# A change to a kernel

A Trainium2 kernel in raw Bass. Each change is traced through the code before it is run; then its result is given, and at the end why.

## The inputs

From the reference program:

~~~python
D_MODEL = 1024
BATCH = 1
SEQ = 256
DEPTH = 2
HEAD_DIM = 128
N_MEM_TOK = 256
MEM_HEADS = 4
MEM_W = MEM_HEADS * HEAD_DIM
A_GROUPS = ((128, 1), (512, 4), (2048, 16))
N_A_GROUPS = len(A_GROUPS)
A_HEADS = 8
A_W = A_HEADS * HEAD_DIM
B_Q_HEADS = 8
B_KV_HEADS = 2
B_GROUP = B_Q_HEADS // B_KV_HEADS
B_W = B_Q_HEADS * HEAD_DIM
B_KV_W = B_KV_HEADS * HEAD_DIM
MIX_W = A_W
BRANCH_W = MIX_W + MEM_W
IN_A = 3 * N_A_GROUPS * A_W + MEM_W + BRANCH_W
IN_B = B_W + 2 * B_KV_W + MEM_W + BRANCH_W
ROPE_THETA = 500000.0
ROT_DIM_A = HEAD_DIM // 4
AXIAL_THETA = 10000.0
GRID_W = 64
Q_BLOCK = 128
EPS = 1e-6
N_A = (DEPTH + 1) // 2
N_B = DEPTH // 2
HEAD_DIM_2 = 64
ROPE_THETA_2 = 10000.0
A_KV_HEADS = 2
A_WINDOW = 128
B_HEADS = 4
IDX_HEADS = 4
IDX_DIM = 64
IDX_TOPK_MAX = 256
IDX_W_SCALE = (IDX_HEADS * IDX_DIM) ** -0.5
C_HEADS = 4
C_NOPE = 64
C_ROPE = 32
C_V = 64
C_Q_RANK = 256
C_KV_RANK = 128
A_Q = A_HEADS * HEAD_DIM_2
A_KV = A_KV_HEADS * HEAD_DIM_2
B_KV = HEAD_DIM_2
def setup_inputs(seed=0):
    out = dict(first_inputs(seed))
    for name, value in second_inputs(seed + 1).items():
        if name != "x":
            out[name + "_2"] = value
    return out
def setup_inputs(seed=0):
    import zlib
    import numpy as np
    out = dict(_drawn_inputs(seed))
    spreads = {}
    factors = {'norm_g': 3.528,
     'mem_norm_g': 8.0,
     'mem_qn_g': 8.0,
     'mem_kn_g': 7.062,
     'qn_a': 8.0,
     'kn_a': 8.0,
     'qn_b': 8.0,
     'kn_b': 8.0,
     'attn_sinks_2': 22.945,
     'c_q_norm_g_2': 8.0,
     'c_kv_norm_g_2': 8.0}
    for name, (base, spread) in spreads.items():
        noise = np.random.default_rng([zlib.crc32(name.encode()), seed]).standard_normal(out[name].shape)
        drawn = base * np.exp(spread * noise) if base else spread * noise
        out[name] = __import__('jax').numpy.asarray(drawn.astype(out[name].dtype))
    for name, factor in factors.items():
        out[name] = (out[name] * factor).astype(out[name].dtype)
    return out
~~~

## The kernel

This version passes the check below. Parts that the changes do not touch are left out, as marked.

~~~python
TOK, D, P = 256, 1024, 128
BIG = 1e30
MARK = -3e38
def constants():
    import numpy as np
    f = np.float32
    parts, cols, at = ([], []), {}, [0, 0]
    def put(name, a, n=0):
        a = np.ascontiguousarray(a, dtype=f).reshape(P, -1)
        cols[name] = (at[n], at[n] + a.shape[1])
        at[n] += a.shape[1]
        parts[n].append(a)
# ... lines 13 to 18 left out
    at[1] = keep = at[0]
# ... lines 20 to 50 left out
class Lane:
    def __init__(self, e, sem, done, counted):
        self.e, self.sem, self.done, self.counted = e, sem, done, counted
        self.n, self.passed, self.q, self.cut, self.stop = 0, {}, 0, 0, 0
    def wait_ge(self, *points):
        for point in points:
            if point is not None and self.passed.get(id(point[0]), 0) < point[1]:
                self.passed[id(point[0])] = point[1]
                self.e.wait_ge(*point)
    def did(self, *event):
        self.n += 1
        if event and not self.counted:
            self.done[event] = (self.sem, self.n)
        return self.sem, 1
    def last(self):
        return (self.sem, self.n) if self.n else None
    def follow(self):
        self.wait_ge(self.last())
        return self.e
# ... lines 70 to 77 left out
class BankOf(dict):
    def __init__(self, first):
        self.first = first
    def __missing__(self, event):
        return self.first
class Bank:
    def __init__(self, t):
        self.t, self.free = t, None
def program(nc, t, out, cols, keep):
# ... lines 87 to 93 left out
    MUL, ADD, SUB, MAX = ALU.mult, ALU.add, ALU.subtract, ALU.max
    COPY, EXP, LN, SQUARE = ACT.Copy, ACT.Exp, ACT.Ln, ACT.Square
# ... lines 96 to 109 left out
    def bc(ap, shape):
        return ap.to_broadcast(shape)
# ... lines 112 to 116 left out
    ident = K("ident")
    rows = sb("rows", P, 1568)
    gcol = sb("gcol", P, 48)
    X = sb("X", P, 2, D)
# ... lines 121 to 124 left out
    qT = sb("qT", P, 4, TOK)
    kT = sb("kT", P, 4, TOK)
    S = sb("S", P, 2, 4, TOK)
    PT = sb("PT", P, 2, 2, 4, P)
    Y = sb("Y", P, 2, 1536)
# ... lines 130 to 133 left out
    H2 = arena[:, :].rearrange("p (t c) -> p t c", t=2)
# ... lines 135 to 150 left out
    maskR = sb("maskR", P, 2, TOK, dt=F32R)
# ... lines 152 to 168 left out
    QC, KVC, KF = qkv[0]
    cT = mKT
    yT2 = [sb("yT2H", P, 8, TOK, at=("hTL", 0), dt=F32R), sb("yT2L", P, 8, TOK, at=("T0", 0), dt=F32R)]
    qL = [Y[:, n, 1024:1536].rearrange("p (j n) -> p j n", j=2) for n in range(2)]
    kL = [kT[:, 1:3, :], sb("kL1", P, 2, TOK, at=("qkv1", 9216))]
    maskC = sb("maskC", P, 2, TOK, at=("qkv1", 4096), dt=F32R)
    ALPHA = float((2 * 2) ** 0.25)
    SC = float(P) ** -0.5
    free6 = qkv_set[1][:, :, :, :].rearrange("p a b c -> p (a b c)").rearrange("p (s a n) -> p s a n", s=6, a=2)
    W = free6[:, 1, :, :]
# ... lines 179 to 182 left out
    SG = sb("SG", P, 2, 16)
    gT = sb("gT", 16, TOK)
    GB = free6[:, 2, :, :]
    hid = [sb(f"hid{n}", P, 2, TOK, at=("S", 2048 * n), dt=F32R) for n in range(4)]
# ... lines 187 to 191 left out
    OH = sb("OH", P, 2, 512, at=("qT", 0), dt=F32R)
# ... lines 193 to 196 left out
    def small(n, *name):
        if name not in small_of:
            if small_at[0] + n > 512:
                small_at[0] = 0
            small_of[name] = small_at[0]
            small_at[0] += n
        a = small_of[name]
        return sm[:, a:a + n]
# ... lines 205 to 215 left out
    def R(name):
        a, b = row_at[name]
        return rows[:, a:b]
    def over_rows(ap, n):
        return ap.rearrange("l n -> (l n)").unsqueeze(0).to_broadcast([P, n])
# ... lines 221 to 225 left out
    def slab(name, width, pieces):
        slab_at[name], slab_w[name] = 2 * len(halves), width
        halves.extend(pieces)
    def cols_slab(name, w, a, b):
        v = w[:, a:b].rearrange("(k p) n -> p k n", p=P)
        slab(name, b - a, [(lambda r: r[:, 0:4 * (b - a)].rearrange("p (k n) -> p k n", k=4), [v[:, 4 * h:4 * h + 4, :]]) for h in range(2)])
# ... lines 232 to 237 stand in the diff
    def down_slab(name, e, l):
        v = t["w_down_2"][l, e].rearrange("(k p) n -> p k n", p=P)
        slab(name, 1024, [(lambda r: r[:, :].rearrange("p (k n) -> p k n", k=2), [v])])
    wa, wb = t["w_in_a"][0], t["w_in_b"][0]
    cols_slab("mk0", t["w_mem_kv"][0], 0, 512)
    cols_slab("mv0", t["w_mem_kv"][0], 512, 1024)
    for u, (hb, g) in enumerate(UN):
# ... lines 245 to 251 left out
    for n in OUT_ORDER:
        slab(f"o0{n}", 1024, by_rows(t["w_out"][0], 4 * n))
# ... lines 254 to 259 left out
    for n in OUT_ORDER_1:
        cols_slab(f"g1{n}", wb, 2048 + 512 * n, 2560 + 512 * n)
    for n in OUT_ORDER_1:
        slab(f"o1{n}", 1024, by_rows(t["w_out"][1], 4 * n))
# ... lines 264 to 272 stand in the diff
                down_slab(f"dn{l}{e - 1}", e - 1, l)
        down_slab(f"dn{l}15", 15, l)
    def start(name):
        return slab_at[name]
# ... lines 277 to 282 left out
    for h, (_, srcs) in enumerate(halves):
# ... lines 284 to 299 left out
    w_high, w_low, w_used = sem("w_high"), sem("w_low"), sem("w_used")
# ... lines 301 to 307 left out
    done, bank_of, counted = {}, BankOf(banks[0]), []
    def at(*event):
        return done[event] if counted else done.get(event)
    def landed(q):
        return w_landed[ring_of[q // 2]], 16 * ring_count[q // 2]
    def write(pe, act, dve, pool, sp, branch):
        for b in banks:
            b.free = None
        turn = {"proj": 0, "att": 0}
        def nothing(n):
            pass
        def sp_load(until):
            while sp.q < min(until, len(halves)):
# ... lines 321 to 329 left out
                dst, a = view(ring[i]), 0
# ... lines 331 to 377 left out
        pe_ahead, pe_to, pe_upto = move(pe, pe_step)
        act_ahead, act_to, act_upto = move(act, act_step)
        dve_ahead, dve_to, dve_upto = move(dve, dve_step)
# ... lines 381 to 389 left out
        def to_heads(name, lhs, ready, dst, key=None):
            proj[name] = (lhs, ready, dst, key)
        def pe_proj_step(name, x, w, q):
            lhs, ready, _, _ = proj[name]
# ... lines 394 to 413 left out
        def pe_proj_by_tiles(name, meanwhile):
            lhs, ready, _, _ = proj[name]
# ... lines 416 to 419 left out
            for i in range(2):
# ... lines 421 to 423 left out
                for kk in range(8):
# ... lines 425 to 427 left out
                    pe.wait_ge((w_low, q + kk // 2 + 1), ready(kk, i))
# ... lines 429 to 434 left out
        def act_proj_out(name):
            _, _, dst, key = proj[name]
            for i in range(2):
                act.wait_ge(at("proj", name, i), at("scale", *key) if key else None)
                act.e.activation(dst(i), bank_of["proj", name, i].t[:, 0:slab_w[name]], COPY,
                                 scale=factor(key)[:, i:i + 1] if key else 1.0).then_inc(*act.did("kept", name, i))
        def kept(name):
            return at("kept", name, 1)
        def y_chunks(label, k, n):
# ... lines 444 to 456 stand in the diff
                        pe.wait_ge(b.free)
                        b.free = at("added", label, i, n)
                    mm = mm3(b.t[:, :], [z[:, 0, i * P:(i + 1) * P] for z in lhs], [z[:, 0, n * 512:(n + 1) * 512] for z in w], k == 0, k == steps - 1)
# ... lines 460 to 464 left out
            if k == steps - 1:
                turn["proj"] = 2
        def pe_out_last_two(label, meanwhile):
            q = pe.q
            pe.q += 2
            k = 10 if label[0] == "o" else 6
            y = y_chunks(label, k, 2)
            for i in range(2):
# ... lines 473 to 479 stand in the diff
                            mm.then_inc(w_used, 1)
                        elif d == 1:
                            mm.then_inc(*pe.did("out", label, i, n))
            done["out", label, 1, 1] = (w_used, q + 2)
            turn["proj"] = 2
        def dve_out(label, tiles=range(2)):
            dve.wait_ge((d_x, 16))
            for i in tiles:
                for n in range(2):
                    x = X[:, i, n * 512:(n + 1) * 512]
                    dve.wait_ge(at("out", label, i, n))
                    dve.e.scalar_tensor_tensor(x, x, 1.0, banks[2 * i + n].t[:, :], MUL, ADD).then_inc(*dve.did("added", label, i, n))
        def att_bank(event, free):
            turn["att"] = (turn["att"] + 1) % 4
            b = bank_of[event] = banks[4 + turn["att"]]
            pe.wait_ge(b.free)
            b.free = free
            return b
        def pe_flip(key, src, n, ready, taken="act"):
            for j0 in range(0, n, 2):
# ... lines 500 to 502 left out
                for j in range(j0, j0 + k):
                    for i in range(2):
                        o = b.t[:, (j - j0) * TOK + i * P:(j - j0) * TOK + (i + 1) * P]
                        tr = pe.e.transpose(o, src(i, j), ident)
# ... lines 507 to 513 left out
        def act_flip_high(key, n, dst, gain=None, meanwhile=nothing):
# ... lines 515 to 523 left out
        def dve_flip_low(key, n, dst, gain=None, meanwhile=nothing):
# ... lines 525 to 539 left out
        def dve_root(key, ss, n, scale, eps, r=None):
# ... lines 541 to 546 left out
            dve.follow().scalar_tensor_tensor(r, a, 1.5, y, ADD, MUL).then_inc(*dve.did("scale", *key))
# ... lines 548 to 562 left out
        def act_head_norm(key, buf, ready, free, n=4, rope=True, off=0):
# ... lines 564 to 569 left out
        def dve_head_norm(key, buf, n=4, gain=None, idx=None, half=None, off=0, amid=None):
# ... lines 571 to 576 left out
            dve.follow().tensor_reduce(ss.rearrange("p (t h) -> p t h", t=2), sq.rearrange("p t (h d) -> p t h d", d=P), AX, ADD).then_inc(*dve.did("sum", *key))
# ... lines 578 to 580 left out
            if gain is not None:
# ... lines 582 to 584 left out
                dve.follow().tensor_tensor(v, v, bc(gain.unsqueeze(1).unsqueeze(1), [P, 2, n, P]), MUL).then_inc(*dve.did("heads", *key))
                return
            s = T0[:, :, 0:n * 2 * half].rearrange("p t (h d) -> p t h d", h=n)
            for x in range(2):
                dve.follow().tensor_tensor(
                    s[:, :, :, x * half:(x + 1) * half], v[:, :, :, (1 - x) * half:(2 - x) * half],
                    bc(TS[half][idx][:, :, x * half:(x + 1) * half].unsqueeze(2), [P, 2, n, half]), MUL).then_inc(*dve.did())
            dve_ahead(1)
            dve.follow().tensor_tensor(v, v, bc(TA[:, idx, :, :].unsqueeze(2), [P, 2, n, P]), MUL).then_inc(*dve.did())
            r32 = v[:, :, :, 0:2 * half]
            dve.follow().tensor_tensor(r32, r32, s, ADD).then_inc(*dve.did("heads", *key))
        def dve_tables(idx, c, s, half, gains):
            dve.wait_ge((d_const, 16), (d_rows, 112))
            for n, gname in enumerate(gains):
                g = R(gname)
                dve.follow().tensor_tensor(TA[:, idx + n, :, :], K(c, 2), bc(g.unsqueeze(1), [P, 2, P]), MUL).then_inc(*dve.did())
                for x in range(2):
                    dve.follow().tensor_tensor(
# ... lines 603 to 612 stand in the diff
        def score_bank(u, x):
            n = u.nk * P
            return bank_of["scores", u.name, x].t[:, 0:4 // u.n_banks * n].rearrange("p (h k) -> p h k", k=n)
        def pe_scores(u, taken="exp"):
            n, i, k = u.nk * P, u.i, u.k0 * P
            for x in range(u.n_banks):
                att_bank(("scores", u.name, x), at(taken, u.name, x if u.n_banks == 2 else 1))
            if u.mask is not None:
                pe.wait_ge(at(*u.mask[1]))
                for x in range(u.n_banks):
                    pe.e.matmul(score_bank(u, x), identR[:, :], bc(u.mask[0].unsqueeze(1), [P, 4 // u.n_banks, n]), start=True, stop=False)
            pe.wait_ge(*u.ready)
            each = 4 // u.n_banks
            for s in range(4):
                mm = pe.e.matmul(score_bank(u, s // each)[:, s % each, :], u.qh(s)[:, i * P:(i + 1) * P], u.kh(s)[:, k:k + n],
                                 start=u.mask is None, stop=u.mask is None or s % each == each - 1)
                if s % each == each - 1:
                    mm.then_inc(*pe.did("scores", u.name, s // each))
        def dve_max(u):
            nb, each = small(4, "nb", u.name), 4 // u.n_banks
            for x in range(u.n_banks):
                h = slice(each * x, each * x + each)
                dve.wait_ge(at("scores", u.name, x))
# ... lines 636 to 642 stand in the diff
            n, nb = u.nk * P, small(4, "nb", u.name)
            each = 4 // u.n_banks
            for s in range(4):
                act.wait_ge(at("max", u.name, s // each))
                act.e.activation(u.S[:, s, 0:n], score_bank(u, s // each)[:, s % each, :], EXP, bias=nb[:, s:s + 1], scale=u.scale,
                                 accum_out=u.den[:, s:s + 1]).then_inc(*act.did("exp", u.name, s // 2))
            if u.sink is not None:
                es = small(4, "es", u.name)
                act.wait_ge(at("es", u.name))
                act.e.activation(es, es, EXP).then_inc(*act.did("sink", u.name))
# ... lines 653 to 666 stand in the diff
                b = att_bank(("turn", u.name, kt), at("emit", u.name) if kt == 0 else at("PT", u.name, 1))
                for s in range(4):
                    pe.wait_ge(at("exp", u.name, s // 2))
                    tr = pe.e.transpose(b.t[:, s * P:(s + 1) * P], u.S[:, s, kt * P:(kt + 1) * P], ident)
                tr.then_inc(*pe.did("turn", u.name, kt))
        def act_turn(u):
            for kt in range(u.nk):
                act.wait_ge(at("turn", u.name, kt))
                act.e.activation(u.PT[:, kt, :, :].rearrange("p h q -> p (h q)"), bank_of["turn", u.name, kt].t[:, :], COPY).then_inc(
                    *act.did("PT", u.name, kt))
        def pe_values(u):
            b = bank_of["turn", u.name, 0]
            pe.wait_ge(*u.v_ready)
            for kt in range(u.nk):
                pe.wait_ge(at("PT", u.name, kt))
# ... lines 682 to 687 stand in the diff
                dve.wait_ge(at("values", u.name))
                dve.follow().tensor_tensor(dst, bank_of["turn", u.name, 0].t[:, 0:4 * dv].rearrange("p (h d) -> p h d", h=4),
                                           bc(r.unsqueeze(2), [P, 4, dv]), MUL).then_inc(*dve.did("emit", u.name))
            return emit
        def pe_run(units, between, behind_scores=nothing):
            for n, u in enumerate(units):
                pe_scores(u)
                behind_scores(n)
                if n:
# ... lines 697 to 726 stand in the diff
            n = int(name[2])
            g, o = G[:, :, n * 512:(n + 1) * 512], T0[:, :, 512:1024]
            if step == 0:
                act.wait_ge(*free)
                act.wait_ge(kept(name))
                act.e.activation(o, g, EXP, scale=-1.0).then_inc(*act.did("sigmoid", name, 0))
            else:
# ... lines 734 to 736 left out
                else:
                    act.e.activation(o, o, EXP, scale=-1.0).then_inc(*act.did("sigmoid", name, 2))
# ... lines 739 to 746 left out
        def pe_flip_y(label, a, n, src, *ready):
            for j0 in range(0, n, 2):
                b = att_bank(("yT", label, a + j0), at("yT", label, a + j0))
                pe.wait_ge(*ready)
                for j in range(j0, j0 + 2):
                    for i in range(2):
                        o = b.t[:, (j - j0) * TOK:(j - j0 + 1) * TOK]
                        if label == "o0":
                            o = o.rearrange("p (c r) -> p r c", r=4)[:, 2 * i:2 * i + 2, :]
                            tr = pe.e.transpose(o, src(i, j), ident)
                        else:
                            tr = pe.e.transpose(o[:, i * P:(i + 1) * P], src(i, j), ident)
                tr.then_inc(*pe.did("turned", "yT", label, a + j0))
        def y_columns(label, j0):
            return y_chunks(label, j0, 2), bank_of["yT", label, j0].t[:, :].rearrange("p (j n) -> p j n", j=2)
        def act_flip_y(label, a, n):
            for j0 in range(a, a + n, 2):
                (high, _), o = y_columns(label, j0)
                act.wait_ge(at("turned", "yT", label, j0))
                act.e.activation(high, o, COPY).then_inc(*act.did("high", "yT", label, j0))
        def dve_flip_y(label, a, n):
            for j0 in range(a, a + n, 2):
# ... lines 769 to 791 stand in the diff
        def gate_dst(n):
            return lambda i: G[:, i, n * 512:(n + 1) * 512]
        for n, dst in (("mk0", qkv[1][1]), ("mv0", mV)):
            to_heads(n, mhT, lambda kk, i: at("mhT", 0, kk - kk % 2), lambda i, dst=dst: dst[:, i, :], ("mem", 0))
        for n, dst in (("mk1", qkv[1][1]), ("mv1", mV)):
            to_heads(n, mhT, lambda kk, i: at("mhT", 1, kk - kk % 2), lambda i, dst=dst: dst[:, i, :], ("mem", 1))
        def from_h(name, which, dst):
            to_heads(name, hT, lambda kk, i: at("hT", which, kk - kk % 2), dst, ("x", "AB".index(which)))
# ... lines 800 to 811 left out
        def few(n):
            return mx1[:, n % 4, :], den1[:, n % 4, :]
        def group_emit(hb, g, i):
            def emit(u):
                values = bank_of["turn", u.name, 0].t[:, :]
                dve.wait_ge(at("values", u.name))
                if g < 2 and hb:
                    dve.follow().tensor_tensor(oG[:, g, i, :], values, G[:, i, 512:1024], MUL).then_inc(*dve.did("emit", u.name))
                elif g < 2 or (hb, i) == (0, 1):
                    dve.follow().tensor_copy(oG[:, g, i, :], values).then_inc(*dve.did("emit", u.name))
                else:
                    if hb:
                        dve.wait_ge(at("gate shared", i))
                    dve.follow().tensor_tensor(oG[:, 1, i, :], values, oG[:, 2, i, :], MUL).then_inc(*dve.did("emit", u.name))
                    dve.follow().tensor_tensor(Y[:, i, hb * 512:(hb + 1) * 512], oG[:, 0, i, :], oG[:, 1, i, :], ADD).then_inc(*dve.did("gated", "o0", hb))
            return emit
        def group_units(u):
            hb, g = UN[u]
            v = qkv[u % 2][2]
            return [Unit(("A", u, i), i, 1 if g else 2, lambda s: qT[:, s, :], lambda s: kT[:, s, :],
                         lambda s, kt, i=i: v[:, i if g else kt, s * P:(s + 1) * P], P, SC, (maskR[:, 0, 0:P] if g else maskR[:, i, :], ("mask", u)), mxA[:, g, i, :], denA[:, g, i, :], group_emit(hb, g, i),
# ... lines 833 to 837 left out
        def pair_units():
            return [Unit(("B", j, i), i, 2, lambda s, j=j: (qT, qT2)[j][:, s, :], lambda s, j=j: kT[:, j, :],
                         lambda s, kt, j=j: kvb[:, kt, 256 + j * P:256 + (j + 1) * P], P, SC,
                         None, *few(2 * j + i), dve_normalized(Y[:, i, j * 512:(j + 1) * 512].rearrange("p (h d) -> p h d", h=4), P),
                         [at("qTB", j, 2), at("kTB", 0)], [kept("bkv")]) for j in range(2) for i in range(2)]
        def chunk(buf, off=0):
# ... lines 844 to 885 left out
        def pe_layer_a():
# ... lines 887 to 899 left out
            for u in range(6):
# ... lines 901 to 914 left out
                units = group_units(u)
# ... lines 916 to 936 left out
        def act_layer_a():
# ... lines 938 to 953 left out
            for u in range(6):
# ... lines 955 to 972 left out
                units = group_units(u)
# ... lines 974 to 1005 left out
        def dve_layer_a():
# ... lines 1007 to 1024 left out
            for u in range(6):
# ... lines 1026 to 1029 left out
                    dve.follow().tensor_copy(maskR[:, 0, 0:P], K(f"mA{g}")).then_inc(*dve.did("mask", u))
# ... lines 1031 to 1044 left out
                units = group_units(u)
# ... lines 1046 to 1101 left out
            dve.follow().tensor_tensor(e3, e3, bc(SS.unsqueeze(1), [P, 3, 8]), MUL).then_inc(*dve.did("shares", hb))
# ... lines 1103 to 1142 left out
            dve.follow().tensor_tensor(e3, e3, bc(SS.unsqueeze(1), [P, 3, 4]), MUL).then_inc(*dve.did("shares", 1, i))
# ... lines 1144 to 1195 left out
        def act_layer_b():
# ... lines 1197 to 1253 left out
            units = mem_units(1) + pair_units()
# ... lines 1255 to 1324 left out
        def dve_added(i, key, ready, sums_in=None):
# ... lines 1326 to 1352 left out
        def pe_flip_x(i, name, src, ready):
            for c, j0 in enumerate((0, 4)):
                b = att_bank(("xT", name, i, j0), (first_turned, c + 1) if name == "exit" else at("xT", name, i, j0))
                pe.wait_ge(ready[c])
                for j in range(4):
                    a = (j0 + j) * P
                    tr = pe.e.transpose(b.t[:, j * P:(j + 1) * P], src[:, i, a:a + P] if src is X else src[:, a:a + P], ident)
# ... lines 1360 to 1365 left out
        def dve_flip_x(i, name):
            for j0 in (0, 4):
                dve.wait_ge(at("high", "xT", name, i, j0))
                dve.e.tensor_tensor(hT[1][:, j0:j0 + 4, i * P:(i + 1) * P], bank_of["xT", name, i, j0].t[:, :].rearrange("p (j n) -> p j n", j=4),
                                    hT[0][:, j0:j0 + 4, i * P:(i + 1) * P].bitcast(F32), SUB).then_inc(*dve.did("xT", name, i, j0))
        def act_flip_exit(way):
            for j0 in (0, 4):
                act.wait_ge(at("turned", "xT", "exit", 0, j0))
                act.e.activation(hT[0][:, j0:j0 + 4, 0:P], bank_of["xT", "exit", 0, j0].t[:, :].rearrange("p (j n) -> p j n", j=4),
                                 COPY).then_inc(*act.did("high", "exit", way, j0))
        def dve_flip_exit(way):
            for j0 in (0, 4):
                dve.wait_ge(at("high", "exit", way, j0))
                dve.e.tensor_tensor(hT[1][:, j0:j0 + 4, 0:P], bank_of["xT", "exit", 0, j0].t[:, :].rearrange("p (j n) -> p j n", j=4),
                                    hT[0][:, j0:j0 + 4, 0:P].bitcast(F32), SUB).then_inc(first_turned, 1)
        def dve_rotate(src, dst, n, w, c, s, *name, scratch=T0):
            h = w // 2
            tmp = scratch[:, :, 0:n * w].rearrange("p t (h d) -> p t h d", h=n)
            dve.follow().tensor_tensor(dst, src, bc(K(c, 2).unsqueeze(2), [P, 2, n, w]), MUL).then_inc(*dve.did())
            for x in range(2):
                dve.follow().tensor_tensor(tmp[:, :, :, x * h:(x + 1) * h], src[:, :, :, (1 - x) * h:(2 - x) * h],
                                           bc(K(s, 2)[:, :, x * h:(x + 1) * h].unsqueeze(2), [P, 2, n, h]), MUL).then_inc(*dve.did())
            dve.follow().tensor_tensor(dst, dst, tmp, ADD).then_inc(*dve.did(*name))
        def index_units(l):
# ... lines 1390 to 1419 stand in the diff
                pe_flip_x(0, "exit", X, [(first_normed, 1), (first_normed, 2)])
            second = [at("added", "o1", 1, c) if l == 0 else (second_normed, c + 1) for c in range(2)]
            def second_tile():
                pe_flip_x(1, l, X, second)
                bias = att_bank(("shift", l), at("shift", l))
                pe.wait_ge((d_late, 32))
                for k_ in range(8):
                    mm = pe.e.matmul(bias.t[:, 0:16], gcol[:, 32 + 8 * l + k_:33 + 8 * l + k_].to_broadcast([P, P]), wr[:, k_, :], start=k_ == 0, stop=k_ == 7)
                mm.then_inc(*pe.did("shift product", l))
            turn["proj"] = 2
            pe_proj_by_tiles(f"h{l}0", second_tile)
            pe_upto(f"h{l}1")
            pe_ahead(3)
            for j0, js in ((0, (0, 1)), (2, (2,))):
                b = att_bank(("cT", l, j0), at("cT", l, j0))
                pe.wait_ge(at("latent", l))
                for j in js:
                    for i in range(2):
                        tr = pe.e.transpose(b.t[:, (j - j0) * TOK + i * P:(j - j0) * TOK + (i + 1) * P], H2[:, i, 1476 + j * P:1604 + j * P], ident)
                tr.then_inc(*pe.did("turned", "cT", l, j0))
# ... lines 1440 to 1452 left out
            pe_flip(("qI", l), chunk(HR, 1024), 2, [at("index", l)])
# ... lines 1454 to 1458 left out
            for name, src in (("qL", QC), ("kL", KF)):
                for j0 in (0, 2):
                    b = att_bank((name, l, j0), at(name, l, j0))
                    pe.wait_ge(at("turns", l))
                    for j in (j0, j0 + 1):
                        for i in range(2):
                            o = (j - j0) * TOK + i * P
                            tr = pe.e.transpose(b.t[0:96, o:o + P], src[:, i, 96 * j:96 * j + 96], ident)
# ... lines 1467 to 1497 stand in the diff
                pe_idle(4, banks[2 + i])
                b = banks[i]
                pe.wait_ge(b.free)
# ... lines 1501 to 1505 left out
            pe_idle(12, att_bank(("idle", l, 2), None))
            b = att_bank(("rank", l), at("rank", l))
# ... lines 1508 to 1514 left out
        def flip_one(key, src, *ready):
            b = att_bank((*key, 0), at(*key, 0))
            pe.wait_ge(*ready)
            for i in range(2):
                tr = pe.e.transpose(b.t[:, i * P:(i + 1) * P], src(i), ident)
            tr.then_inc(*pe.did("turned", *key, 0))
        def act_mix_layer(l):
# ... lines 1522 to 1551 left out
            def relu(u):
                n = u.nk * P
                for x in range(u.n_banks):
                    act.wait_ge(at("scores", u.name, x))
                    act.e.activation(u.S[:, 4 // u.n_banks * x:4 // u.n_banks * (x + 1), 0:n], score_bank(u, x), ACT.Relu).then_inc(
# ... lines 1557 to 1561 left out
            for name, dst in (("qL", qL), ("kL", kL)):
                for j0 in (0, 2):
                    act.wait_ge(at("turned", name, l, j0))
                    act.e.activation(dst[j0 // 2][0:96, :, :], bank_of[name, l, j0].t[0:96, :].rearrange("p (j n) -> p j n", j=2), COPY).then_inc(
                        *act.did(name, l, j0))
            relu(index[1])
            latent, others = mix_units(l)
            def between(n):
                act_ahead(1)
                if n == 3:
# ... lines 1572 to 1592 stand in the diff
                for j0 in (0, 4):
                    act.wait_ge(at("turned", "xT", ("router", l), i, j0))
                    act.e.activation(xT[:, j0:j0 + 4, i * P:(i + 1) * P], bank_of["xT", ("router", l), i, j0].t[:, :].rearrange("p (j n) -> p j n", j=4),
                                     COPY).then_inc(*act.did("xT", ("router", l), i, j0))
            act.wait_ge(at("logits", l, 1))
            act.e.activation(small(32, "n32", 0, l), small(32, "n32", 0, l), EXP, scale=-1.0).then_inc(*act.did("scores", l))
            for i in range(2):
                act.wait_ge(at("x", f"p{l}", i, 1))
                act.e.activation(xs[0][:, i, :], X[:, i, :], COPY).then_inc(*act.did("xs_high", l, i))
# ... lines 1602 to 1604 left out
        def dve_mix_layer(l):
# ... lines 1606 to 1610 left out
            dve.follow().tensor_copy(maskR[:, :, :], K("mW", 2)).then_inc(*dve.did("maskW", l))
            dve.follow().tensor_copy(maskC[:, :, :], K("mC", 2)).then_inc(*dve.did("maskC", l))
# ... lines 1613 to 1621 left out
                    dve.follow().scalar_tensor_tensor(H2[:, i, a:a + w], H2[:, i, a:a + w], r[:, i:i + 1], R(f"{g}{l}"), MUL, MUL).then_inc(*dve.did("latent", l))
# ... lines 1623 to 1657 left out
            def best_mask(i):
# ... lines 1659 to 1661 left out
                dve.follow().tensor_tensor(mB[:, i, 0:n], w, K("mC", 2)[:, i, 0:n], ADD).then_inc(*dve.did("chosen", l, i))
# ... lines 1663 to 1668 left out
            latent, others = mix_units(l)
            def between(n):
# ... lines 1671 to 1676 left out
                    index_scores(index[1])
                if n == 3:
                    best(0, 3)
                if n == 4:
# ... lines 1681 to 1687 stand in the diff
                    dve_rotate(heads(H2, 768, 5), heads(HR, 640, 5), 5, 64, "cH", "sH", scratch=KF)
                    dve.follow().tensor_copy(HR[:, :, 960:1024], HR[:, :, 896:960]).then_inc(*dve.did("sparse", l))
                if n == 1:
                    best_mask(0)
                if 0 < n < 5:
# ... lines 1693 to 1708 stand in the diff
                dve_middle(i, (f"p{l}",), ln_loaded(l, 1))
            for i in range(2):
                dve_row_scale(i, (f"p{l}",))
            dve_scaled(0, (f"p{l}",))
# ... lines 1713 to 1716 left out
        def dve_xs_low(l, i):
            dve.wait_ge(at("xs_high", l, i))
            dve.follow().tensor_tensor(xs[1][:, i, :], X[:, i, :], xs[0][:, i, :].bitcast(F32), SUB).then_inc(*dve.did("xs", l))
        def dve_route(l):
# ... lines 1721 to 1724 left out
            for i in range(2):
                dve.wait_ge(at("router", l, i))
                dve.follow().scalar_tensor_tensor(n32[0][:, 16 * i:16 * i + 16], banks[i].t[:, 0:16], small(1, "r", "ln", i, f"p{l}")[:, 0:1],
                                                  small(16, "shift", l), MUL, ADD).then_inc(*dve.did("logits", l, i))
# ... lines 1729 to 1776 left out
        def pe_all(l):
# ... lines 1778 to 1782 left out
            for i in range(2):
                tr = pe.e.transpose(b.t[0:16, i * P:(i + 1) * P], SG[:, i, :], ident)
# ... lines 1785 to 1901 left out
        def dve_finish(l, way, ready, sums_in=(None, None)):
# ... lines 1903 to 1927 left out
        def pe_few(l):
# ... lines 1929 to 1949 left out
            def turned(e):
                b = att_bank((*way, "turn", e), at(*way, "gh", e))
                pe.wait_ge(at(*way, "hid", e))
                for f_ in range(2):
                    tr = pe.e.transpose(b.t[:, f_ * P:(f_ + 1) * P], T0[:, e % 2, 256 + f_ * P:256 + (f_ + 1) * P], ident)
# ... lines 1955 to 1990 left out
            for e in range(16):
# ... lines 1992 to 2008 left out
                if e in (1, 2):
                    i = e - 1
                    b = att_bank((*way, "OHT", i), at(*way, "OHT", i))
                    for g in range(4):
                        tr = pe.e.transpose(b.t[:, g * P:(g + 1) * P], OH[:, i, g * P:(g + 1) * P].bitcast(F32), ident)
# ... lines 2014 to 2026 left out
        def act_few(l):
# ... lines 2028 to 2034 left out
            def turned(e):
# ... lines 2036 to 2071 left out
        def dve_few(l):
# ... lines 2073 to 2081 left out
            def turned(e):
                dve.wait_ge(at(*way, "gh_high", e))
                z = gh[2 * (e % 2):2 * (e % 2) + 2]
                dve.e.tensor_tensor(z[1][:, :, :], bank_of[(*way, "turn", e)].t[:, 0:256].rearrange("p (f n) -> p f n", f=2),
                                    z[0][:, :, :].bitcast(F32), SUB).then_inc(*dve.did(*way, "gh", e))
# ... lines 2087 to 2189 left out
~~~

## The check

Each version is built for the chip and then run in the instruction-level simulator with its race detector on. The run must end, and the outputs must be finite and agree with the reference within bounds. A version can fail by a data race, a semaphore race, a deadlock, NaN or inf, wrong values, a read of memory that it has not written, or a refusal by the build. The simulator fills memory that was never written with NaN and refuses most reads of bytes that still belong to an earlier tile. The race detector takes semaphore waits and drains, with what follows from them, as order. Queue order serves between TensorE's matmuls and transposes, except in the row-tile case below; on another engine it does not order a compute instruction's write after an earlier compute instruction's read, whatever the distance. It also counts as data races, when nothing orders them, two engines on one PSUM bank and 32-partition quadrant, reads included; two matmuls from different row tiles of one tiling mode into one bank and quadrant; and two Pool instructions in which different Q7 cores both read or both write the same 16 partitions, the cores being counted from each operand's start partition. A wait on an engine's compute instruction covers its earlier compute instructions. Most reads of SBUF or PSUM bytes last written under another tensor's name are refused, padding included.

## Change 1, to the kernel above

~~~diff
--- before.py
+++ after.py
@@ -232,6 +232,9 @@
     def by_rows(w, k0):
         v = w[k0 * P:(k0 + 4) * P, :].rearrange("(k p) n -> p k n", p=P)
         return [(lambda r: r[:, :].rearrange("p (k n) -> p k n", k=2), [v[:, 2 * h:2 * h + 2, :]]) for h in range(2)]
+    def two_chunks(w, a, b):
+        v = w.rearrange("(k p) n -> p k n", p=P)
+        return [(lambda r: r[:, :].rearrange("p (k n) -> p k n", k=2), [v[:, a:b + 1:b - a, :]])]
     def gate_up(name, e, l):
         v = [t[n][l, e].rearrange("(k p) n -> p k n", p=P) for n in ("w_gate_2", "w_up_2")]
         slab(name, 512, [(lambda r: r[:, :].rearrange("p (k n) -> p k n", k=4), [a[:, 4 * h:4 * h + 4, :] for a in v]) for h in range(2)])
@@ -264,9 +267,8 @@
     for l in range(2):
         for n, (a, b) in enumerate(SPLITS):
             cols_slab(f"h{l}{n}", t["w_in_2"][l], a, b)
-        four = by_rows(t["w_out_2"][l], 0) + by_rows(t["w_out_2"][l], 4)
-        slab(f"p{l}0", 1024, [four[3], four[0]])
-        slab(f"p{l}1", 1024, [four[1], four[2]])
+        slab(f"p{l}0", 1024, two_chunks(t["w_out_2"][l], 6, 7) + two_chunks(t["w_out_2"][l], 0, 2))
+        slab(f"p{l}1", 1024, two_chunks(t["w_out_2"][l], 1, 3) + two_chunks(t["w_out_2"][l], 4, 5))
         for e in range(16):
             gate_up(f"gu{l}{e}", e, l)
             if e:
@@ -444,13 +446,18 @@
             if label[0] == "p":
                 return [z[:, k:k + n, :] for z in yT2]
             return [yTH[:, k:k + n, :], yTL[0][:, k:k + n, :] if k < 4 else yTL[1][:, k - 4:k - 4 + n, :]]
+        def y_ready(label, k, i):
+            if label[0] == "o":
+                return at("yT", label, k - k % 2)
+            l = int(label[1])
+            return at("yT", (("C", l, i), ("W", l, 0, i), ("W", l, 1, i), ("S", l, i))[k // 2])
         def pe_out_step(name, x, w, q):
             label = name[:2]
             order = {"o0": OUT_ORDER, "o1": OUT_ORDER_1}.get(label, [0, 1])
             k, steps = 4 * order.index(int(name[2])) + x, 4 * len(order)
             lhs = y_chunks(label, k, 1)
-            pe.wait_ge(at("yT", label, k - k % 2))
-            for i in range(2):
+            for i in range(2):
+                pe.wait_ge(y_ready(label, k, i))
                 for n in range(2):
                     b = banks[2 * i + n]
                     if k == 0:
@@ -473,7 +480,7 @@
                 for d in range(2):
                     meanwhile(i, d)
                     w = quarter_parts(q + d)
-                    pe.wait_ge((w_low, q + d + 1), at("yT", label, k) if label[0] == "o" else at("yT", label, k, i))
+                    pe.wait_ge((w_low, q + d + 1), y_ready(label, k, i))
                     for n in range(2):
                         mm = mm3(banks[2 * i + n].t[:, :], [z[:, d, i * P:(i + 1) * P] for z in y], [z[:, 0, n * 512:(n + 1) * 512] for z in w], False, d == 1)
                         if i == 1 and n == 1:
@@ -603,10 +610,11 @@
                         TS[half][idx + n][:, :, x * half:(x + 1) * half], K(s, 2)[:, :, x * half:(x + 1) * half],
                         bc(g[:, (1 - x) * half:(2 - x) * half].unsqueeze(1), [P, 2, half]), MUL).then_inc(*dve.did("tables", c))
         class Unit:
-            def __init__(self, name, i, nk, qh, kh, vh, dv, scale, mask, mx, den, emit, ready, v_ready, sink=None, k0=0, n_banks=None):
+            def __init__(self, name, i, nk, qh, kh, vh, dv, scale, mask, mx, den, emit, ready, v_ready, sink=None, k0=0, n_banks=None, pairs=None, chunk=0):
                 self.name, self.i, self.nk, self.qh, self.kh, self.vh, self.dv, self.scale, self.mask = name, i, nk, qh, kh, vh, dv, scale, mask
                 self.mx, self.den, self.emit, self.ready, self.v_ready, self.sink, self.k0 = mx, den, emit, ready, v_ready, sink, k0
                 self.n_banks = n_banks or nk
+                self.pairs, self.chunk = pairs, chunk
                 parity[0] ^= 1
                 self.S, self.PT = S[:, parity[0], :, :], PT[:, parity[0], :, :, :]
         parity = [0]
@@ -636,7 +644,7 @@
                 dve.follow().tensor_reduce(u.mx[:, h], score_bank(u, x), AX, MAX).then_inc(*dve.did())
                 if u.sink is not None:
                     dve.wait_ge((d_rows, 160))
-                    dve.follow().scalar_tensor_tensor(u.mx[:, h], u.mx[:, h], u.scale, u.sink[:, h], MUL, MAX).then_inc(*dve.did())
+                    dve.follow().scalar_tensor_tensor(u.mx[:, h], u.mx[:, h], u.scale, u.sink[:, x, :], MUL, MAX).then_inc(*dve.did())
                 dve.follow().tensor_scalar(nb[:, h], u.mx[:, h], -1.0 if u.sink is not None else -u.scale, None, MUL).then_inc(
                     *dve.did("max", u.name, x))
         def act_exp(u):
@@ -653,14 +661,14 @@
         def dve_sink(u):
             if u.sink is not None:
                 es, nb = small(4, "es", u.name), small(4, "nb", u.name)
-                dve.follow().tensor_tensor(es, u.sink, nb, ADD).then_inc(*dve.did("es", u.name))
+                dve.follow().tensor_tensor(es.rearrange("p (x j) -> p x j", x=2), u.sink, nb.rearrange("p (x j) -> p x j", x=2), ADD).then_inc(*dve.did("es", u.name))
         def dve_one_over_sum(u):
             r = small(4, "r", u.name)
             dve.wait_ge(at("exp", u.name, 1))
             if u.sink is not None:
                 dve.wait_ge(at("sink", u.name))
                 dve.follow().tensor_tensor(u.den, u.den, small(4, "es", u.name), ADD).then_inc(*dve.did())
-            dve.follow().reciprocal(r, u.den).then_inc(*dve.did())
+            dve.follow().reciprocal(r, u.den).then_inc(*dve.did("one over sum", u.name))
             return r
         def pe_turn(u):
             for kt in range(u.nk):
@@ -682,6 +690,29 @@
                 for s in range(4):
                     mm = pe.e.matmul(b.t[:, s * u.dv:(s + 1) * u.dv], u.PT[:, kt, s, :], u.vh(s, kt), start=kt + s == 0, stop=kt == u.nk - 1, skip_group_check=True)
             mm.then_inc(*pe.did("values", u.name))
+        def pe_values_turned(u):
+            b = bank_of["turn", u.name, 0]
+            r = small(4, "r", u.name)
+            pe.wait_ge(*u.v_ready)
+            for kt in range(u.nk):
+                pe.wait_ge(at("PT", u.name, kt))
+                for c, pair in enumerate(u.pairs):
+                    for n, s in enumerate(pair):
+                        mm = pe.e.matmul(b.t[64 * n:64 * n + 64, c * P:(c + 1) * P], u.vh(s, kt), u.PT[:, kt, s, :],
+                                         start=kt + c == 0, stop=kt == u.nk - 1, skip_group_check=True)
+            pe.wait_ge(at("one over sum", u.name))
+            for c, pair in enumerate(u.pairs):
+                for n, s in enumerate(pair):
+                    mm = pe.e.matmul(b.t[64 * n:64 * n + 64, 256 + c * P:256 + (c + 1) * P], r[:, s:s + 1].to_broadcast([P, 64]), ident,
+                                     start=True, stop=True, skip_group_check=True)
+            mm.then_inc(*pe.did("values", u.name))
+        def dve_turned_emit(u):
+            b = bank_of["turn", u.name, 0].t
+            dve.wait_ge(at("shares kept", u.name))
+            dve.follow().tensor_tensor(mix_output(u), b[:, 0:256], mix_output(u), MUL).then_inc(*dve.did("emit", u.name))
+        def act_one_over(u):
+            act.wait_ge(at("values", u.name))
+            act.e.activation(mix_output(u), bank_of["turn", u.name, 0].t[:, 256:512], COPY).then_inc(*act.did("shares kept", u.name))
         def dve_normalized(dst, dv):
             def emit(u):
                 r = dve_one_over_sum(u)
@@ -697,30 +728,38 @@
                     pe_turn(units[n - 1])
                 between(2 * n)
                 if n:
-                    pe_values(units[n - 1])
+                    (pe_values_turned if units[n - 1].pairs else pe_values)(units[n - 1])
                 between(2 * n + 1)
             pe_turn(units[-1])
             between(2 * len(units))
-            pe_values(units[-1])
+            (pe_values_turned if units[-1].pairs else pe_values)(units[-1])
         def act_run(units, between, behind_scores=nothing):
             for n, u in enumerate(units):
                 behind_scores(n)
                 if n:
                     act_turn(units[n - 1])
                 act_exp(u)
+                if n and units[n - 1].pairs:
+                    act_one_over(units[n - 1])
                 between(2 * n)
                 between(2 * n + 1)
             act_turn(units[-1])
+            if units[-1].pairs:
+                act_one_over(units[-1])
             between(2 * len(units))
         def dve_run(units, between, behind_scores=nothing):
             for n, u in enumerate(units):
                 dve_max(u)
                 dve_sink(u)
+                if n and units[n - 1].pairs:
+                    dve_one_over_sum(units[n - 1])
                 behind_scores(n)
                 between(2 * n)
                 if n:
                     units[n - 1].emit(units[n - 1])
                 between(2 * n + 1)
+            if units[-1].pairs:
+                dve_one_over_sum(units[-1])
             between(2 * len(units))
             units[-1].emit(units[-1])
         def act_silu(name, step, *free):
@@ -769,23 +808,18 @@
                 (high, low), o = y_columns(label, j0)
                 dve.wait_ge(at("high", "yT", label, j0))
                 dve.e.tensor_tensor(low, o, high.bitcast(F32), SUB).then_inc(*dve.did("yT", label, j0))
-        def pe_flip_y_tile(label, a, i, src, ready):
-            b = att_bank(("yT", label, a, i), at("yT", label, a, i))
-            pe.wait_ge(ready)
-            for j in range(2):
-                tr = pe.e.transpose(b.t[:, j * P:(j + 1) * P], src(i, j), ident)
-            tr.then_inc(*pe.did("turned", "yT", label, a, i))
-        def y_columns_tile(label, a, i):
-            dst = [z[:, a:a + 2, i * P:(i + 1) * P] for z in yT2]
-            return dst, bank_of["yT", label, a, i].t[:, 0:2 * P].rearrange("p (j n) -> p j n", j=2)
-        def act_flip_y_tile(label, a, i):
-            (high, _), o = y_columns_tile(label, a, i)
-            act.wait_ge(at("turned", "yT", label, a, i))
-            act.e.activation(high, o, COPY).then_inc(*act.did("high", "yT", label, a, i))
-        def dve_flip_y_tile(label, a, i):
-            (high, low), o = y_columns_tile(label, a, i)
-            dve.wait_ge(at("high", "yT", label, a, i))
-            dve.e.tensor_tensor(low, o, high.bitcast(F32), SUB).then_inc(*dve.did("yT", label, a, i))
+        def y_part(u):
+            return [z[:, u.chunk:u.chunk + 2, u.i * P:(u.i + 1) * P] for z in yT2]
+        def mix_output(u):
+            a = 128 * u.chunk
+            return Y[:, u.i, a:a + 256]
+        def act_y_high(u):
+            act.wait_ge(at("emit", u.name))
+            act.e.activation(y_part(u)[0], mix_output(u).rearrange("p (c n) -> p c n", c=2), COPY).then_inc(*act.did("high", "yT", u.name))
+        def dve_y_low(u):
+            high, low = y_part(u)
+            dve.wait_ge(at("high", "yT", u.name))
+            dve.e.tensor_tensor(low, mix_output(u).rearrange("p (c n) -> p c n", c=2), high.bitcast(F32), SUB).then_inc(*dve.did("yT", u.name))
         def dve_gated(label, n):
             c = slice(n * 512, (n + 1) * 512)
             dve.follow().tensor_tensor(Y[:, :, c], Y[:, :, c], G[:, :, c], MUL).then_inc(*dve.did("gated", label, n))
@@ -1390,30 +1424,20 @@
             return [Unit(("I", l, i), i, i + 1, lambda s: qI[(s // 2) * 64:(s // 2) * 64 + 64, s % 2, :],
                          lambda s: kI[(s // 2) * 64:(s // 2) * 64 + 64, 0, :], None, 64, 1.0, None, None, None, None,
                          [at("qI", l, 0), at("kI", l, 0)], None, n_banks=2) for i in range(2)]
-        def dve_by_pairs(i):
-            def emit(u):
-                r = dve_one_over_sum(u)
-                y = Y[:, i, 512:768].rearrange("p (b a d) -> p a b d", a=2, b=2)
-                dve.wait_ge(at("values", u.name))
-                for x in range(2):
-                    dve.follow().tensor_tensor(
-                        y[:, x, :, :], bank_of["turn", u.name, 0].t[:, 128 * x:128 * x + 128].rearrange("p (b d) -> p b d", b=2),
-                        bc(r[:, 2 * x:2 * x + 2].unsqueeze(2), [P, 2, 64]), MUL).then_inc(*dve.did("emit", u.name))
-            return emit
         def mix_units(l):
+            sinks = R(f"sink{l}").rearrange("p (x u j) -> p u x j", x=2, u=2)
             latent = [Unit(("C", l, i), i, i + 1, lambda s: qL[s // 2][0:96, s % 2, :], lambda s: kL[s // 2][0:96, s % 2, :], lambda s, kt: KVC[:, kt, s * P + 64:s * P + 128], 64,
-                           96.0 ** -0.5, (maskC[:, i, 0:P * (i + 1)], ("maskC", l)), *few(i), dve_normalized(Y[:, i, 768:1024].rearrange("p (h d) -> p h d", h=4), 64),
-                           [at("qL", l, 2), at("kL", l, 2)], [at("KVC", l, 1)]) for i in range(2)]
-            windowed = [Unit(("W", l, x, i), i, i + 1, lambda s, x=x: qT[64 * x:64 * x + 64, s, :], lambda s, x=x: kT[64 * x:64 * x + 64, 0, :],
-                             lambda s, kt, x=x: H2[:, kt, 640 + 64 * x:704 + 64 * x], 64, 0.125, (maskR[:, i, 0:P * (i + 1)], ("maskW", l)), *few(2 * x + i),
-                             dve_normalized(Y[:, i, 256 * x:256 * x + 256].rearrange("p (h d) -> p h d", h=4), 64),
-                             [at("qT3", l, 2), at("kT3", l, 0)], [kept(f"h{l}3")],
-                             sink=R(f"sink{l}")[:, 4 * x:4 * x + 4]) for x in range(2) for i in range(2)]
+                           96.0 ** -0.5, (maskC[:, i, 0:P * (i + 1)], ("maskC", l)), *few(i), dve_turned_emit,
+                           [at("qL", l, 2), at("kL", l, 2)], [at("KVC", l, 1)], pairs=((0, 1), (2, 3)), chunk=0) for i in range(2)]
+            windowed = [Unit(("W", l, x, i), i, i + 1, lambda s, x=x: qT[s // 2 * 64:s // 2 * 64 + 64, 2 * x + s % 2, :], lambda s: kT[s // 2 * 64:s // 2 * 64 + 64, 0, :],
+                             lambda s, kt: H2[:, kt, 640 + s // 2 * 64:704 + s // 2 * 64], 64, 0.125, (maskR[:, i, 0:P * (i + 1)], ("maskW", l)), *few(2 * x + i),
+                             dve_turned_emit, [at("qT3", l, 2), at("kT3", l, 0)], [kept(f"h{l}3")],
+                             sink=sinks[:, x, :, :], n_banks=2, pairs=((0, 1), (2, 3)), chunk=2 + 2 * x) for x in range(2) for i in range(2)]
             chosen = [Unit(("S", l, i), i, i + 1, lambda s: qI[(s // 2) * 64:(s // 2) * 64 + 64, s % 2, :],
                            lambda s: kI[(s // 2) * 64:(s // 2) * 64 + 64, 0, :], lambda s, kt: H2[:, kt, 1088:1152], 64, 0.125, (mB[:, i, 0:P * (i + 1)], ("chosen", l, i)),
-                           *few(2 + i), dve_by_pairs(i), [at("qS", l, 0), at("kS", l, 0)], [kept(f"h{l}1")], n_banks=2) for i in range(2)]
+                           *few(2 + i), dve_turned_emit, [at("qS", l, 0), at("kS", l, 0)], [kept(f"h{l}1")], n_banks=2, pairs=((0, 2), (1, 3)), chunk=6) for i in range(2)]
             return latent, windowed + chosen
-        OUT_AT = {5: (0, 2, 2), 9: (2, 2, 4)}
+        OUT_AT = {5: 4, 9: 6}
         def pe_mix_layer(l):
             if l:
                 turn["att"] = 3
@@ -1467,31 +1491,23 @@
                     tr.then_inc(*pe.did("turned", name, l, j0))
             pe_scores(index[1], "relu")
             latent, others = mix_units(l)
-            def outputs(a, n, at_):
-                pe_flip_y(f"p{l}", at_, n, lambda i, j: Y[:, i, (a + j) * P:(a + j + 1) * P], at("emit", {6: latent[1], 0: others[1], 2: others[3], 4: others[5]}[a].name))
             def between(n):
                 pe_ahead(1)
                 if n == 3:
                     pe_flip(("qT3", l), chunk(HR), 4, [at("queries", l)])
             pe_run(latent, between)
             flip_one(("kT3", l), lambda i: HR[:, i, 512:640], at("windowed", l))
-            outputs(6, 2, 0)
             pe_upto(f"p{l}0", 2)
-            def last_outputs(i):
-                pe_flip_y_tile(f"p{l}", 6, i, lambda i, j: Y[:, i, (4 + j) * P:(5 + j) * P], at("emit", others[4 + i].name))
             def between(n):
-                if n == 12:
-                    last_outputs(0)
                 if n % 2 == 0 and n:
                     pe_ahead(1)
                 if n == 5:
                     pe_flip(("qS", l), chunk(HR, 640), 2, [at("sparse", l)])
                     flip_one(("kS", l), lambda i: HR[:, i, 896:1024], at("sparse", l))
                 if n in OUT_AT:
-                    outputs(*OUT_AT[n])
-                    pe_upto(f"p{l}0", OUT_AT[n][2] + 2)
+                    pe_upto(f"p{l}0", OUT_AT[n])
             pe_run(others, between)
-            pe_out_last_two(f"p{l}", lambda i, d: last_outputs(1) if (i, d) == (0, 1) else None)
+            pe_out_last_two(f"p{l}", lambda i, d: None)
             assert pe.q == end(f"p{l}1")
             for i in range(2):
                 pe_flip_x(i, ("router", l), middle[i], [at("middle", f"p{l}", i, c) for c in range(2)])
@@ -1572,21 +1588,21 @@
                     act_flip(("qT3", l), 4, qT)
             act_run(latent, between)
             act_flip(("kT3", l), 1, kT)
-            act_flip_y(f"p{l}", 0, 2)
+            for u in latent:
+                act_y_high(u)
             act_upto(f"p{l}0", 2)
             def between(n):
-                if n == 12:
-                    act_flip_y_tile(f"p{l}", 6, 0)
                 if n % 2 == 0 and n:
                     act_ahead(1)
                 if n == 5:
                     act_flip(("qS", l), 2, qI)
                     act_flip(("kS", l), 1, kI)
+                if n % 2 == 1 and n > 1:
+                    act_y_high(others[n // 2 - 1])
                 if n in OUT_AT:
-                    act_flip_y(f"p{l}", OUT_AT[n][2], 2)
-                    act_upto(f"p{l}0", OUT_AT[n][2] + 2)
+                    act_upto(f"p{l}0", OUT_AT[n])
             act_run(others, between)
-            act_flip_y_tile(f"p{l}", 6, 1)
+            act_y_high(others[5])
             act_to(f"p{l}1")
             for i in range(2):
                 act_add_and_norm(i, (f"p{l}",))
@@ -1681,7 +1697,8 @@
                     dve.wait_ge(kept(f"h{l}3"))
                     dve_rotate(heads(H2, 512, 2), heads(HR, 512, 2), 2, 64, "cH", "sH", "windowed", l)
             dve_run(latent, between)
-            dve_flip_y(f"p{l}", 0, 2)
+            for u in latent:
+                dve_y_low(u)
             dve_upto(f"p{l}0", 2)
             def behind_scores(n):
                 if n == 0:
@@ -1693,16 +1710,17 @@
                     best(1, 2)
                 if n == 4:
                     best_mask(1)
+                if n > 1:
+                    dve_y_low(others[n - 2])
             def between(n):
                 if n == 12:
-                    dve_flip_y_tile(f"p{l}", 6, 0)
+                    dve_y_low(others[4])
                 if n % 2 == 1 and n > 1 or n == 12:
                     dve_ahead(1)
                 if n in OUT_AT:
-                    dve_flip_y(f"p{l}", OUT_AT[n][2], 2)
-                    dve_upto(f"p{l}0", OUT_AT[n][2] + 2)
+                    dve_upto(f"p{l}0", OUT_AT[n])
             dve_run(others, between, behind_scores)
-            dve_flip_y_tile(f"p{l}", 6, 1)
+            dve_y_low(others[5])
             dve.q = end(f"p{l}1")
             for i in range(2):
                 dve_added(i, (f"p{l}",), [at("out", f"p{l}", i, c) for c in range(2)])
~~~

### Trace

1. Hunks in order.
- `two_chunks` and the `p{l}0`/`p{l}1` slabs: `w_out_2` now streams in chunk order 6,7 / 0,2 / 1,3 / 4,5.
- `y_ready`: the waits of `pe_out_step` and `pe_out_last_two` become per unit and tile.
- `Unit`: `pairs`, `chunk`. Sinks become `[P,2,2]` views.
- `pe_values_turned`, `dve_turned_emit`, `act_one_over`: new use of the turn bank, `Y`, and column `r` of `sm`.
- The run loops place those calls.
- The tile flips go; `act_y_high` and `dve_y_low` write `yT2` from `Y`.
- `mix_units`: new head order, `n_banks=2` for W, new Y columns. `OUT_AT` holds only limits.

2. Weight order. `v[:, a:b + 1:b - a, :]` gives 6:8:1, 0:3:2, 1:4:2 and 4:6:1, two chunks each, so every piece is still `[P,2,1024]` and each slab has two halves. The C unit has `chunk=0` and meets rows 6,7. For W, `qT[s // 2 * 64..., 2 * x + s % 2]` replaces `qT[64 * x..., s]`, whose head was 4x+s. The new head is 4(s//2)+2x+s%2. For x=0 the pairs are heads (0,1) and (4,5), row chunks 0 and 2; for x=1 they are (2,3) and (6,7), chunks 1 and 3. This matches. For S the old emit put s at head 2(s%2)+s//2, so pairs (0,2),(1,3) are heads (0,1),(2,3), rows 4,5. This matches as well.

3. Sinks. `"p (x u j) -> p u x j"` gives head 4x+2u+j. `sinks[:, x]` for unit x, indexed by bank s//2, yields heads 4(s//2)+2x+j, the same as the queries. `u.mx[:, h]` is `[P,2]` and `u.sink[:, x, :]` is `[P,2]` because W has two banks for both tiles. `es` viewed `(x j)` keeps order s.

4. Does W now put two row tiles in one bank? s=0,1 read partitions 0-63 and write bank 0 of the unit; s=2,3 read 64-127 and write bank 1, by `score_bank(u, s // each)` with each=2. The C unit for i=0 keeps one bank, but all its operands start at partition 0. Closed.

5. Accumulation in `pe_values_turned`. For kt=0, c=0, the matmuls n=0 (partitions 0-63) and n=1 (64-127) both have start=True. The Trainium skill (PSUM) says a start clears the bank's bits over the quadrants written, so quadrants 0,1 and then 2,3 are cleared. c=1 has start=False on clear bits and overwrites columns 128-255. At kt=1 all four add. The reciprocal matmuls use start=True again, which clears bits and not data, after every accumulation is over. Columns 256-511 get sum over k of r[k]·ident[k,q] = r[q] on 64 rows each, the shape that `b[:, 0:256]` needs. All are full K=128, so one row tile. Stationary width is 64 and moving width 128, both legal; a broadcast stationary operand also stands in the `gcol` matmul.

6. The turn bank. PE overwrites it after `at("PT", u.name, kt)`, ACT's read of the transposes. ACT reads columns 256:512 after `values`; DVE reads 0:256 after `shares kept`. The engines are strictly one after another, and the bank's `free` is `emit`, the last. The multiply has one PSUM input and one SBUF input. No collision.

7. Could PE read `r` before it exists? `dve_one_over_sum(units[n - 1])` signals `"one over sum"` and PE waits for it. It runs once per paired unit: inside the loop for all but the last, then once behind it. `den` slots: S0 reuses `few(2)` of W10; exp(S0) waits for max(S0), which DVE issues at n=4, behind the W10 reciprocal at n=3 (each `follow()` waits). Safe. The new PE call of `small` may shift allocation in `sm`; the order and total of those allocations are in lines left out.

8. Cycles. At trip n: PE does scores(n), turn(n-1), between(2n), values(n-1). DVE does max(n), reciprocal(n-1), y_low(n-2), between(2n), emit(n-1). ACT does turn(n-1), exp(n), share copy(n-1), then y_high(n-1). values(n-1) needs scores(n), exp(n-1), PT and reciprocal(n-1), all earlier. y_high(n-1) needs emit(n-1), which needs the share copy placed before it. y_low(n-2) needs y_high(n-2), one ACT trip earlier.
Bank turns in `others`, with letters for four banks: W00 scores a,b; W01 scores c,d; turn W00 a; W10 scores b,c; turn W01 d,a, where a needs emit W00, issued at n=1. The flips take b,c; W11 scores d,a, where d needs emit W01, issued at DVE n=2. Turn W10 b; S0 scores c,d; turn W11 a,b, where b needs emit W10 from n=3. S1 scores c,d; turn S0 a needs emit W11 from n=4. None waits on a later item.

9. Does PE at n=5 of `between` need `others[1]` too early? `y_low(others[1])` stands in `behind_scores(3)`, behind max of W11, whose scores PE issues at trip 3. If `pe_upto` ran the steps, that would be a cycle. The body of `move` is left out, but the counts identify it: `pe_ahead(1)` runs at 2,4,6,8,10,12, which is six steps, and `pe_out_last_two` takes `k = 6`; `pe_upto(f"h{l}1")` is followed by `pe_ahead(3)`. So `upto` is a limit. Step k=2 runs at 6, behind scores W11. k=4 runs at 10, behind scores S1, and `y_low(others[3])` is in `behind_scores(5)`. Closed.

10. The latent run. PE values(C0) now needs DVE's reciprocal behind between(0) and between(1). The pe steps at between 0..3 are the last of the h slabs; with four steps a slab, h3 takes 0..3, and DVE's printed wait on `kept(h3)` is for a late between, with the C1 reciprocal placed before `between(2 * len(units))`. PE issues the last of these steps, at 3, before values(C1). DVE's earlier between lines are left out.

11. `yT2` lies over `hTL` and `T0`. The removed flips ordered PE's projection reads before ACT's writes. Now `act_y_high(latent[0])` waits for emit(C0) only, but ACT has already passed `at("values")` of C1 in `act_one_over(units[-1])`, and PE issued its h steps before those matmuls; matmuls complete in order according to the Trainium skill (tensor engine). DVE's low write waits for the ACT high write. Closed.

12. `yT2` coverage. y_high: m=3,5,7,9,11 give `others[0..4]`, then `others[5]`. y_low: `behind_scores` 2..5 gives 0..3, `between(12)` gives 4, then 5. Every chunk and tile is written once; the keys `("yT", name)` equal those of `y_ready`. `mix_output` columns are 0:256, 256:512, 512:768, 768:1024, clear of `qL` at 1024:1536. Other aliases of `Y` are in lines left out. The DVE in-place result reaches `y_low` through ACT's wait on `emit`.

13. Weighing. Mapping, bits, banks and waits close. The riskiest new access is PE's read of `r` with ACT's copy from the values bank, closed by `pe.wait_ge(at("one over sum", u.name))` and `dve.wait_ge(at("shares kept", u.name))`. What remains open is unseen placement in `sm` and `Y`. The forecast is a pass.

Verdict before the run: it passes the check (chance of passing: 77 in 100).

### Result

The version passed the check. It also gave the right result on a Trainium2 chip.

## Why change 1 passed

A near version failed with a data race:

~~~text
PsumBankConflict: PSUM bank conflict (core 0): Activation READ(bank7) and the earlier PE WRITE(bank7) both use PSUM bank 7, partitions 0-31, and nothing orders them: the earlier instruction is PE instruction #2753 and engine Activation is only synchronized with PE instructions through #2750.
Prior Instruction I-6479 :  PE Matmult out=[dt.float32@bank7_set+128:[[512, 64], [1, 128]]] in=[dt.float32@PT_61_set+1280:[[2048, 128], [1, 128]], dt.float32@qkv0_55_set+1344:[[3072, 128], [1, 64]]] start_tensor_calc=False stop_tensor_calc=True tile_size=(128, 64) tile_position=(0, 0) 
[cut]
~~~

From that version to this one:

~~~diff
--- before.py
+++ after.py
@@ -695,10 +695,4 @@
             r = small(4, "r", u.name)
             pe.wait_ge(*u.v_ready)
-            pe.wait_ge(at("PT", u.name, 0), at("one over sum", u.name))
-            for c, pair in enumerate(u.pairs):
-                for n, s in enumerate(pair):
-                    mm = pe.e.matmul(b.t[64 * n:64 * n + 64, 256 + c * P:256 + (c + 1) * P], r[:, s:s + 1].to_broadcast([P, 64]), ident,
-                                     start=True, stop=True, skip_group_check=True)
-            mm.then_inc(*pe.did("shares", u.name))
             for kt in range(u.nk):
                 pe.wait_ge(at("PT", u.name, kt))
@@ -707,11 +701,16 @@
                         mm = pe.e.matmul(b.t[64 * n:64 * n + 64, c * P:(c + 1) * P], u.vh(s, kt), u.PT[:, kt, s, :],
                                          start=kt + c == 0, stop=kt == u.nk - 1, skip_group_check=True)
+            pe.wait_ge(at("one over sum", u.name))
+            for c, pair in enumerate(u.pairs):
+                for n, s in enumerate(pair):
+                    mm = pe.e.matmul(b.t[64 * n:64 * n + 64, 256 + c * P:256 + (c + 1) * P], r[:, s:s + 1].to_broadcast([P, 64]), ident,
+                                     start=True, stop=True, skip_group_check=True)
             mm.then_inc(*pe.did("values", u.name))
         def dve_turned_emit(u):
             b = bank_of["turn", u.name, 0].t
-            dve.wait_ge(at("values", u.name), at("shares kept", u.name))
+            dve.wait_ge(at("shares kept", u.name))
             dve.follow().tensor_tensor(mix_output(u), b[:, 0:256], mix_output(u), MUL).then_inc(*dve.did("emit", u.name))
         def act_one_over(u):
-            act.wait_ge(at("shares", u.name))
+            act.wait_ge(at("values", u.name))
             act.e.activation(mix_output(u), bank_of["turn", u.name, 0].t[:, 256:512], COPY).then_inc(*act.did("shares kept", u.name))
         def dve_normalized(dst, dv):
~~~

The easiest place to break was the turn bank of each paired unit, which PE, after ACT has read the transposes, fills with two groups of matmuls: value products in columns 0-255, and `r[:, s:s + 1].to_broadcast([P, 64])` against `ident` in columns 256-511. ACT reads the second half and DVE the first. The deciding rule, from the message and the Trainium skill's PSUM page, is that two engines on one bank and 32-partition quadrant must be ordered, disjoint columns included.

Here both groups of matmuls precede the single `mm.then_inc(*pe.did("values", u.name))`. ACT waits for it in `act.wait_ge(at("values", u.name))`, and DVE waits for `at("shares kept", u.name)`, which ACT raises after its copy. So PE, ACT and DVE use the bank one after another.

The near version issued the share matmuls first, signalled `"shares"`, and let ACT copy on that signal while PE went on with the value matmuls in the same bank. Its message shows this: an Activation read of bank7 against PE #2753, a Matmult from `PT_61_set` into `bank7_set+128`, with Activation synchronized only through #2750. The operands fit a value matmul of a paired unit; the Activation read is likely the copy in `act_one_over`, which the message does not name.

The trace in hindsight. The forecast was right. Step 6 decided it: PE, ACT and DVE take the turn bank "strictly one after another", and step 13 ranked that bank among the riskiest accesses. Step 5 has the accumulation bits right: the late start=True clears bits only after the sums are complete. Step 10 is partly a guess about the `h` slabs, and steps 7, 9, 10 and 12 touch left-out lines (allocation in `sm`, the body of `move`, early `between` lines, aliases of `Y`). The pass settles those doubts for the simulator, and the chip gave the right result too.

To carry over. When one PSUM bank and 32-partition quadrant receives two groups of matmuls and another engine reads the first group's columns, check that the reader waits for the last matmul into that bank, or that PE waits for the reader before it issues the second group, because disjoint columns do not separate engines.
